# A change to a kernel

A Trainium2 kernel in raw Bass. Each change is traced through the code before it is run; then its result is given, and at the end why.

## The inputs

From the reference program:

~~~python
D_MODEL = 1024
BATCH = 1
SEQ = 1024
DEPTH = 1
GRID_W = 64
CTX_LEN = 256
RWKV_WIDTH = 512
RWKV_HEAD = 64
RWKV_HEADS = RWKV_WIDTH // RWKV_HEAD
DECAY_LORA = 32
AAA_LORA = 32
GATE_LORA = 96
DIFF_WIDTH = D_MODEL - RWKV_WIDTH
DIFF_HEAD = 64
DIFF_HEADS = DIFF_WIDTH // (2 * DIFF_HEAD)
D_FF = 2816
CONV_W = 3
Q_BLOCK = 128
ROPE_THETA = 10000.0
NORM_EPS = 1e-6
LN_X_EPS = 64e-5
SUBLN_EPS = 1e-5
ATTN_SCALE = DIFF_HEAD ** -0.5
RWKV_SPLITS = (RWKV_WIDTH, 2 * RWKV_WIDTH, 3 * RWKV_WIDTH,
               3 * RWKV_WIDTH + DECAY_LORA, 3 * RWKV_WIDTH + DECAY_LORA + AAA_LORA)
RWKV_COLS = 3 * RWKV_WIDTH + DECAY_LORA + AAA_LORA + GATE_LORA
DIFF_QK = DIFF_HEADS * 2 * DIFF_HEAD
DIFF_V = DIFF_HEADS * 2 * DIFF_HEAD
IN_COLS = RWKV_COLS + 2 * DIFF_QK + DIFF_V
N_META = 16
FOURIER_GROUPS = 4
FOURIER_GROUP_DIM = 128
FOURIER_WIDTH = FOURIER_GROUPS * FOURIER_GROUP_DIM
CONV_HEADS = 8
CONV_HEAD_DIM = 64
CONV_WIDTH = CONV_HEADS * CONV_HEAD_DIM
CONV_TAPS = 3
def setup_inputs(seed=0):
    out = dict(first_inputs(seed))
    for name, value in second_inputs(seed + 1).items():
        if name != "x":
            out[name + "_2"] = value
    return out
def setup_inputs(seed=0):
    import zlib
    import numpy as np
    out = dict(_drawn_inputs(seed))
    spreads = {}
    factors = {'w2_fwd': 5.618,
     'a0_fwd': 8.0,
     'w2_bwd': 6.193,
     'a0_bwd': 8.0,
     'ln_x_w': 11.568,
     'ln_x_b': 29.327,
     'lam_q2': 7.03,
     'subln_w': 8.343,
     'ffn_conv_b': 3.419,
     'b_gates_2': 8.0,
     'conv_b_mix_2': 8.0,
     'g_mix_post_2': 3.672,
     'g_ffn_pre_2': 3.297,
     'conv_b_ffn_2': 7.119,
     'g_ffn_post_2': 16.993,
     'r_k': 3.762,
     'lam_k1': 2.829}
    for name, (base, spread) in spreads.items():
        noise = np.random.default_rng([zlib.crc32(name.encode()), seed]).standard_normal(out[name].shape)
        drawn = base * np.exp(spread * noise) if base else spread * noise
        out[name] = jnp.asarray(drawn.astype(out[name].dtype))
    for name, factor in factors.items():
        out[name] = (out[name] * factor).astype(out[name].dtype)
    return out
~~~

## The kernel

This version passes the check below. Parts that the changes do not touch are left out, as marked.

~~~python
import math
from contextlib import ExitStack, contextmanager
import numpy as np
import concourse.bass as bass
from concourse import mybir
ALU = mybir.AluOpType
ACT = mybir.ActivationFunctionType
AX = mybir.AxisListType
F32 = mybir.dt.float32
F32R = mybir.dt.float32r
P = 128
D = 1024
KD = D // P
SEQ = 1024
CTX = 256
ALL = CTX + SEQ
# ... lines 17 to 24 left out
PAIRS = RW // P
HEADS = 4
RWKV_COLS = 1696
CH = 64
NB = 4
BT = CH * NB
GRID_W = 64
KEYT = ALL // P
EM = math.exp(-0.5)
class Kit:
    def sem(self, name):
# ... lines 36 to 41 stand in the diff
            yield block
        if self.taken:
            nc.clear_and_free_semaphores(self.taken)
            nc.all_engine_barrier()
        self.taken = []
# ... lines 47 to 70 left out
    at, col, placed = 0, {}, []
    for name, src, n in rows:
# ... lines 73 to 81 left out
    def at(name, cols, offset, dt=F32, parts=P):
        n = int(np.prod(cols))
        k.top = max(k.top, offset + 4 * n)
        return nc.alloc_sbuf_tensor_at(name, [parts] + list(cols), dt, offset=base + offset)
    k.at = at
# ... lines 87 to 108 left out
    k.xs = [at(f"xs{s}", [1296], 32768 + 5184 * s) for s in range(2)]
# ... lines 110 to 119 left out
    for kk in range(KD):
        last = nc.tensor.matmul(k.psum[0:2, bank, :], k.silu_c[:, kk, :], w[:, kk, :],
                                start=(kk == 0), stop=(kk == KD - 1))
# ... lines 123 to 125 left out
        last = nc.tensor.matmul(k.psum[:, bank, c0 + 2 * j:c0 + 2 * j + 2], row[0:2, j * P:(j + 1) * P],
                                k.ident[0:2, 0:2], start=True, stop=True)
# ... lines 128 to 130 left out
class Front:
# ... lines 132 to 134 left out
        sem, at = k.sem, k.at
        self.nc, self.k = nc, k
        ins = k.ins
# ... lines 138 to 167 left out
    def load_tile(self, sp, n):
        src, r, at = self.tiles[n]
# ... lines 170 to 173 left out
        sp.dma_start(self.rows[j][:, :], src[r:r + P, :]).then_inc(self.row_landed[j], 16)
# ... lines 175 to 178 left out
    def sync(self, sp, first_weights):
# ... lines 180 to 183 left out
        for name, src, n, at in self.early:
            sp.dma_start(self.stage[at:at + n, 0, :], src).then_inc(self.early_landed, 16)
# ... lines 186 to 192 left out
        sp.dma_start(*tiles_of(k.x_dram, k.xT[:, :, CTX:ALL])).then_inc(self.x_stored, 16)
        for dst, src in ((k.halves, k.ins["halves_k"]), (k.id64, k.ins["id64_k"])):
            sp.dma_start(dst[:, :], src).then_inc(self.tables, 16)
        sp.wait_ge(self.summed, 4)
    def gpsimd(self, pool):
# ... lines 198 to 203 left out
        for name, src, n, at in self.late:
            pool.dma_start(self.stage[at % P:at % P + n, at // P, :], src).then_inc(self.late_landed, 16)
# ... lines 206 to 213 left out
        for kk in range(KD):
# ... lines 215 to 272 left out
    def scalar_late(self, act):
        nc, k = self.nc, self.k
        act.wait_ge(self.mod_kept, 5)
        for kk in range(KD):
# ... lines 277 to 282 left out
            nc.scalar.activation(k.h_hi[:, kk, :], self.hat(kk, 0, ALL), ACT.Copy).then_inc(self.high, 1)
    def vector_early(self, dve):
# ... lines 285 to 308 left out
        for kk in range(KD):
            nc.vector.tensor_tensor(self.hat(kk, 0, ALL), k.xT[:, kk, :], acc(k, 0, ALL), ALU.mult).then_inc(self.hatted, 1)
# ... lines 311 to 324 left out
        for c0, c1, gain, shift in self.sides(kk):
# ... lines 326 to 332 left out
    def vector_late(self, dve):
        nc, k = self.nc, self.k
        self.shift(dve, 0)
        for kk in range(KD):
# ... lines 337 to 340 left out
        cols = self.k.n_batches * P
# ... lines 342 to 350 left out
STEPS = 5 * PAIRS
FIRST_STEP = 5
# ... lines 353 to 358 left out
def projection_memory(nc, k):
    low, high = 43136, 186496
    k.set = [k.at(f"step_set{s}", [4, 512], low + 8192 * s) for s in range(2)]
    k.bon = [k.at(f"bonus_part{s}", [512], low + 16384 + 2048 * s) for s in range(2)]
    k.kx = [k.at(f"k_in{s}", [ALL], low + 20480 + 5120 * s) for s in range(2)]
    k.rr = k.at("r_in", [ALL], low + 30720)
# ... lines 365 to 373 left out
    k.lo_tmp = k.at("lora_low", [ALL], low + 30720)
    k.cos, k.sin = k.at("rope_cos", [SEQ], high), k.at("rope_sin", [SEQ], high + 4096)
    k.qk_hi = k.at("qk_hi", [ALL], high + 8192, F32R)
    k.qk_lo = k.at("qk_lo", [ALL], high + 13312, F32R)
    k.sqk = [k.at(f"k_squares{c}", [512], (high + 18432, high + 20480, 14336)[c]) for c in range(3)]
    k.kkp = k.at("kk_part", [512], high + 22528)
# ... lines 380 to 388 stand in the diff
    every = [(0, 512), (512, 512), (1024, 256)]
    tokens_first = [(CTX, 512), (CTX + 512, 512), (0, CTX)]
# ... lines 391 to 397 stand in the diff
    z_done, z_kept, a_done, a_kept = (sem(f"in_{n}") for n in ("z_done", "z_kept", "a_done", "a_kept"))
    gate_done, gate_kept, gate_stored = sem("in_gate_done"), sem("in_gate_kept"), [sem(f"in_gate_stored{s}") for s in range(2)]
    sq_ready, sums_done, sums_kept = (sem(f"in_{n}") for n in ("sq_ready", "sums_done", "sums_kept"))
    rep_ready, norm_done, kk_ready = (sem(f"in_{n}") for n in ("rep_ready", "norm_done", "kk_ready"))
    factor_ready, cum_done, exps_done, prod_done = (sem(f"in_{n}") for n in ("factor_ready", "cum_done", "exps_done", "prod_done"))
# ... lines 403 to 416 stand in the diff
    ropes_upto = lambda n: sum(1 for m in range(n + 1) if roped(m))
    v_stores_upto = lambda n: 16 * sum(1 for m in range(n % 2, n + 1, 2) if kind(m) == "V")
    at_tile_of = {t: n for n, t in enumerate(IN_TILES)}
    step_dmas = lambda g: 16 * sum(2 if m % 5 == 0 else 1 for m in range(g % 2, g + 1, 2))
# ... lines 421 to 423 left out
    segments = ((0, CTX, 0), (CTX, SEQ, CTX + 1))
    dest = lambda n: {"g": k.kx[1], "l": k.vv, "k": k.kx[IN_TILES[n][1] % 2], "r": k.rr, "v": k.vv}[kind(n)]
    conv_row = lambda n: {"g": 0, "l": 12, "r": 0, "k": 4, "v": 8}[kind(n)] + IN_TILES[n][1]
    for_scalar, for_vector = k.psum[:, 6, :], k.psum[:, 7, :]
# ... lines 428 to 433 stand in the diff
            def weights(n):
                c = w_cols(n)
# ... lines 436 to 439 left out
                sp.dma_start(k.gate_dram[i // 2][:, (i % 2) * 512:(i % 2) * 512 + 512], k.bon[i % 2][:, :]).then_inc(gate_stored[i % 2], 16)
            def store_step(g):
# ... lines 442 to 448 stand in the diff
            def store_centred(p, c):
                c0, m = PARTS[c]
                sp.wait_ge(centred, 3 * p + c + 1)
                sp.dma_start(k.vc_dram[p][:, c0:c0 + m], k.vst[:, 0:m]).then_inc(centred_stored, 16)
            def store_tile(n):
                h, m = IN_TILES[n][1], width(n)
                if kind(n) == "V":
                    sp.wait_ge(acc_read, n + 1)
                    sp.dma_start(k.v_dram[h], k.xs[n % 2][:, 0:ALL]).then_inc(v_stored[n % 2], 16)
                elif roped(n):
                    to = k.q_dram if kind(n) == "q" else k.k_dram
# ... lines 460 to 471 stand in the diff
                    store_bonus(p, 1)
                if not is_conv(n):
# ... lines 474 to 481 left out
            for n in range(TOTAL + 1):
                if n + 2 < TOTAL:
                    sp.wait_ge(w_low, n + 2)
# ... lines 485 to 497 stand in the diff
            for d, name in enumerate(("fwd", "bwd")):
# ... lines 499 to 504 left out
        def _(pe):
            mm = nc.tensor.matmul
# ... lines 507 to 528 left out
            def learning(g):
# ... lines 530 to 534 left out
                last.then_inc(a_done, 1)
                asked["a"] += 1
            def gate(i):
                p, half = divmod(i, 2)
                scalar_bank_free()
                if i == 0:
                    pe.wait_ge(consts, 1)
# ... lines 542 to 564 left out
            def mean(p, c):
# ... lines 566 to 568 left out
                mm(for_vector[:, 0:m], k.halves[:, :], k.vv[:, c0:c0 + m], start=True, stop=True).then_inc(mean_done, 1)
                asked["mean"] += 1
            def bonus(p, c):
                vector_bank_free()
                pe.wait_ge(bonus_in, 2 * p + c)
                mm(for_vector[:, :], k.halves[:, :], k.bon[c - 1][:, :], start=True, stop=True).then_inc(bonus_done, 1)
# ... lines 575 to 608 left out
            for n in range(1, TOTAL):
# ... lines 610 to 613 left out
                if n >= 2:
                    pe.wait_ge(acc_read, n - 1)
# ... lines 616 to 628 left out
        def _(act):
# ... lines 630 to 634 left out
            def xs_free(n):
# ... lines 636 to 638 left out
                if n >= 2 and kind(n - 2) == "V":
                    act.wait_ge(v_stored[n % 2], v_stores_upto(n - 2))
            def take_tile(n):
# ... lines 642 to 648 stand in the diff
                elif roped(n):
                    for j in range(4):
                        last = nc.scalar.activation(k.xs[s][quarters[j ^ 1], 0:SEQ], tokens(s)[quarters[j], :], ACT.Copy)
                    if kind(n) == "K":
                        act.wait_ge(worked, worked_upto(n - 1))
                        if kind(n - 1) == "V":
                            act.wait_ge(v_stored[(n - 1) % 2], v_stores_upto(n - 1))
                        last = nc.scalar.activation(k.xs[1 - s][:, SEQ:ALL], k.psum[:, 3 * s + 2, 0:CTX], ACT.Copy)
                    last.then_inc(turned, 1)
                else:
                    nc.scalar.activation(k.xs[s][:, 0:SEQ], tokens(s), ACT.Copy)
                    nc.scalar.activation(k.xs[s][:, SEQ:ALL], k.psum[:, 3 * s + 2, 0:CTX], ACT.Copy).then_inc(acc_read, 1)
            def rope_high(n):
                i = ropes_upto(n)
                act.wait_ge(rotated, i)
                if i > 1:
                    act.wait_ge(qk_stored, 32 * (i - 1))
                nc.scalar.activation(k.qk_hi[:, 0:width(n)], k.xs[1 - n % 2][:, 0:width(n)], ACT.Copy,
                                     scale=-0.125 if kind(n) == "q" else 1.0).then_inc(high, 1)
            def keep_rates(g):
                p, _, subs = step_subs(g)
                if g >= 2:
                    act.wait_ge(step_stored[g % 2], step_dmas(g - 2))
# ... lines 672 to 676 left out
            def keep_learning(g):
                p, c, subs = step_subs(g)
                act.wait_ge(a_done, g + 1)
# ... lines 680 to 684 left out
                if c and subs[0][0] == 0:
                    if p:
                        act.wait_ge(bonus_stored[c - 1], 16 * p)
# ... lines 688 to 726 left out
            for n in range(TOTAL):
# ... lines 728 to 732 left out
                if n == 0:
# ... lines 734 to 737 left out
                    nc.scalar.activation(k.kx[1][:, CTX:ALL], k.kx[1][:, CTX:ALL], ACT.Sigmoid).then_inc(gate_in, 1)
# ... lines 739 to 767 left out
        def _(dve):
            tt, stt = nc.vector.tensor_tensor, nc.vector.scalar_tensor_tensor
            def weight_low(n):
                dve.wait_ge(w_high, n + 1)
                tt(k.w_lo[:, n % 2, :], k.w_raw[:, 0, :], k.w_hi[:, n % 2, :].bitcast(F32), ALU.subtract).then_inc(w_low, 1)
            def repeat(p, c):
# ... lines 774 to 779 left out
                nc.vector.tensor_copy(k.rep[:, 0:m].rearrange("p (a b) -> p a b", b=CH),
                                      inv.unsqueeze(2).to_broadcast([P, m // CH, CH])).then_inc(rep_ready, 1)
# ... lines 782 to 805 left out
            def products(g):
                p, c, subs = step_subs(g)
                s = k.set[g % 2]
                kx, rr, kk = k.kx[p % 2], k.rr, k.kkp
# ... lines 810 to 827 left out
                if both:
                    tt(t, t, rr[:, c0:c0 + m], ALU.mult).then_inc(bonus_in, 1)
                dve.drain()
                for d, c0, m, o in subs:
                    q, dec = s[:, 2, o:o + m], s[:, 3, o:o + m]
                    if d == 0:
                        tt(q[:, 1:m], kk[:, 1:m], dec[:, 0:m - 1], ALU.mult)
                    else:
                        tt(q[:, 0:m - 1], kk[:, 0:m - 1], dec[:, 1:m], ALU.mult)
# ... lines 837 to 844 stand in the diff
                dve.wait_ge(bonus_done, 2 * p + c)
                stt(out=k.bon[c - 1][:, :], in0=for_vector[:, :], scalar=0.5, in1=k.vv[:, c0:c0 + m],
                    op0=ALU.mult, op1=ALU.mult).then_inc(bonus_kept, 1)
            def centre(p, c):
                c0, m = PARTS[c]
                dve.wait_ge(mean_done, 3 * p + c + 1)
                if 3 * p + c:
                    dve.wait_ge(centred_stored, 16 * (3 * p + c))
                stt(out=k.vst[:, 0:m], in0=for_vector[:, 0:m], scalar=-1.0 / CH, in1=k.vv[:, c0:c0 + m],
                    op0=ALU.mult, op1=ALU.add).then_inc(centred, 1)
            def conv(n):
# ... lines 856 to 859 left out
                dve.wait_ge(acc_read, n + 1)
                for c in (0, 1 + CTX, 2 + ALL):
                    nc.vector.memset(k.xs[s][:, c:c + 1], 0.0)
                if IN_TILES[n] == ("r", 0):
# ... lines 864 to 874 stand in the diff
                dve.drain()
            def rotate(n):
                s, i = n % 2, ropes_upto(n)
                turn, rot = k.xs[s][:, 0:SEQ], k.xs[1 - s][:, 0:SEQ]
                if i == 1:
                    dve.wait_ge(tables, 32)
                if kind(n - 1) == "V":
                    dve.wait_ge(v_stored[1 - s], v_stores_upto(n - 1))
# ... lines 883 to 885 left out
                tt(rot, tokens(s), k.cos[:, :], ALU.mult).then_inc(acc_read, 1)
                dve.drain()
                tt(rot, rot, turn, ALU.add).then_inc(rotated, 1)
# ... lines 889 to 902 left out
            nc.vector.memset(k.keep[:, 0:512:CH], 0.0).then_inc(consts, 1)
            for n in range(TOTAL):
# ... lines 905 to 938 left out
                if n == 3:
                    dve.wait_ge(lora_high, 1)
                    tt(k.lo_tmp[0:32, :], k.vv[0:32, :], k.lz[0:32, :].bitcast(F32), ALU.subtract)
                    tt(k.lo_tmp[32:64, :], k.vv[32:64, :], k.la[32:64, :].bitcast(F32), ALU.subtract).then_inc(lora_low, 1)
# ... lines 943 to 956 left out
    ins = k.ins
# ... lines 958 to 964 left out
class Direction:
    def __init__(self, u, kb, qv, m1, e, tt, x, w1, yg, h):
        self.u, self.kb, self.qv = u, kb, qv
        self.m1, self.e = m1, e
        self.tt, self.x = tt, x
        self.w1 = w1
        self.yg, self.h = yg, h
MOD_LATER = 32
MOD_COLS = 1024
def rwkv_memory(nc, k):
    k.ym_at = 180032
# ... lines 976 to 998 stand in the diff
    k.dir = [half(d) for d in range(2)]
    assert o[0] <= k.ym_at, o[0]
def head_sums(nc, k, bank, src, c0, tiles):
    for t in range(tiles):
        last = nc.tensor.matmul(k.psum[:, bank, 2 * t:2 * t + 2], src[:, c0 + t * P:c0 + (t + 1) * P],
# ... lines 1004 to 1006 left out
def rwkv(nc, k):
    rwkv_memory(nc, k)
    sem = k.sem
    U = CH * 4
    Q = 5
    sides = lambda e: slice(64 * e, 64 * e + 64)
    chunks = lambda x: x.rearrange("p (c n) -> p c n", c=NB)
    start_col = lambda q, d: 0 if q == 0 else (q * BT if d == 0 else (Q - q) * BT)
    G = Q * PAIRS
    pair = lambda g: divmod(g, Q)
    y_index = lambda g: (Q - 1) * (g // Q) + g % Q - 1
    chunk = lambda j, d: j if d == 0 else NB - 1 - j
    level_bank = [k.psum[:, d, :] for d in range(2)]
    h_bank = [k.psum[:, 2 + d, :] for d in range(2)]
    y_bank = k.psum[:, 4, :]
    pool_bank = lambda n: k.psum[:, 5 + n % 3, :]
    n_of = lambda q, item: ITEMS * q + item
    mod_cols = 16 * P
# ... lines 1025 to 1033 stand in the diff
    mod_added, mod_done = sem("scan_mod_added"), sem("scan_mod_done")
    cleared = sem("scan_cleared")
# ... lines 1036 to 1044 left out
    with k.stage(nc) as block:
        @block.sync
        def _(sp):
            def unit(g):
                p, q = pair(g)
# ... lines 1050 to 1066 stand in the diff
            for g in range(3, G):
                for d in range(2):
                    sp.wait_ge(g_kept[d], g - 2)
                unit(g)
# ... lines 1071 to 1081 left out
        def _(pool):
            for i in range(4 * KD):
# ... lines 1084 to 1087 left out
                pool.dma_start(k.mod_w[i % 3][:, :], w_mod[:, kk, c:c + MOD_COLS]).then_inc(mod_landed[i % 3], 16)
        @block.tensor
        def _(pe):
            mm = nc.tensor.matmul
# ... lines 1092 to 1113 left out
            def wide(q, d, e):
                s, v = k.dir[d], sides(e)
                u = s.u[q % 3]
                n = n_of(q, 4 * d + 2 + e)
                out = pool_bank(n)
# ... lines 1119 to 1126 stand in the diff
                n = n_of(q, 8 + d)
                out = pool_bank(n)
# ... lines 1129 to 1131 left out
                for c in range(NB):
# ... lines 1133 to 1163 left out
            def solve(q, d):
# ... lines 1165 to 1167 left out
                for c in range(NB):
                    for h in range(2):
                        u, e = sides(h), 1 - h
                        last = mm(b[u, c * P:(c + 1) * P], s.tt[u, 1 + q % 2, c, :], s.e[q % 2][u, c, 2 + e:5:2 - e, :],
                                  start=True, stop=True)
                last.then_inc(w_done[d], 1)
            def gather(q, d):
                s, b = k.dir[d], level_bank[d]
                pe.wait_ge(w_kept[d], q + 1)
# ... lines 1177 to 1183 stand in the diff
            def own(q, d):
                s, m1, turned = k.dir[d], k.dir[d].m1[q % 2], k.dir[d].e[q % 2]
                pe.wait_ge(w_kept[d], q + 1)
                if q:
                    pe.wait_ge(h_kept[d], NB * q)
                for j in range(NB):
# ... lines 1190 to 1204 left out
            def chain(q, j):
                for d in range(2):
# ... lines 1207 to 1211 left out
                    if q or j:
                        pe.wait_ge(h_kept[d], NB * q + j)
# ... lines 1214 to 1285 left out
            for half in range(2):
                scales(PAIRS - 1, half, level_bank[half])
        @block.vector
        def _(dve):
            def keep_wide(q, d, e):
                n = n_of(q, 4 * d + 2 + e)
# ... lines 1292 to 1300 stand in the diff
                dve.drain()
                for e in range(2):
                    u = sides(1 - e)
                    nc.vector.tensor_tensor(s.tt[u, 1 + q % 2], s.m1[q % 2][u, :, e, 0:CH],
                                            k.maskl[d][u, 0, :].unsqueeze(1).to_broadcast([64, NB, CH]), ALU.mult)
            def add_eye(q, d):
                s = k.dir[d]
# ... lines 1308 to 1310 left out
            def turn_first(q, d):
                s = k.dir[d]
                dve.drain()
                nc.vector.transpose(s.tt[:, 0].rearrange("p c n -> p (c n)"),
                                    s.tt[:, 1 + q % 2].rearrange("p c n -> p (c n)")).then_inc(t_ready[d], 1)
# ... lines 1316 to 1320 left out
            def update(q, d, level):
# ... lines 1322 to 1324 left out
                nc.vector.tensor_tensor(new, new, level_bank[d][:, BT:2 * BT], ALU.subtract).then_inc(u_kept[d], 1)
                if level < 4:
                    dve.drain()
                    nc.vector.transpose(flat[:, 1 + q % 2], new).then_inc(t_turned[d], 1)
            def keep_g(q, d):
# ... lines 1330 to 1336 stand in the diff
            def mod_add(i):
                b, kk = divmod(i, KD)
                out = k.mod_sum[:, b * MOD_COLS:(b + 1) * MOD_COLS]
                dve.wait_ge(mod_landed[i % 3], 16 * (i // 3) + 16)
                if kk == 0:
                    nc.vector.tensor_scalar(out, k.mod_w[i % 3][:, :], k.silu_c[:, kk, 0:1], None,
# ... lines 1343 to 1354 left out
            def repeat_inverse(f):
# ... lines 1356 to 1358 left out
                nc.vector.tensor_copy(k.spread[:, :].rearrange("p (a b) -> p a b", b=CH),
                                      stat[:, 32:48].unsqueeze(2).to_broadcast([P, 16, CH])).then_inc(fin_rep, 1)
# ... lines 1361 to 1373 left out
            nc.vector.memset(k.zero[:, :], 0.0).then_inc(cleared, 1)
            dve.wait_ge(consts, 64)
# ... lines 1376 to 1433 left out
        def _(act):
            def keep_late(q, d, e):
                n = n_of(q, 4 * d + e)
                act.wait_ge(late_done, 4 * q + 2 * d + e + 1)
                if q > 1 and e == 0:
                    act.wait_ge(h_done[d], NB * (q - 2) + 1)
# ... lines 1440 to 1442 left out
            def keep_start(q, d):
                s, out = k.dir[d], pool_bank(n_of(q, 8 + d))
                act.wait_ge(s_done, 2 * q + d + 1)
                nc.scalar.activation(s.e[q % 2][:, :, 4, :], chunks(out[:, 0:BT]), ACT.Copy).then_inc(s_kept, 1)
# ... lines 1447 to 1455 left out
            def keep_h(q, j):
                p, part = pair(q)
                for d in range(2):
                    c = chunk(j, d)
                    end = start_col(part, d) // CH + c
                    act.wait_ge(h_done[d], NB * q + j + 1)
                    nc.scalar.activation(k.dir[d].h[:, (j + 1) % NB, :], h_bank[d][:, j * CH:(j + 1) * CH], ACT.Copy,
                                         scale=k.dec[:, p, d, end:end + 1]).then_inc(h_kept[d], 1)
                if j == NB - 1 and part:
# ... lines 1465 to 1467 left out
                    for d in range(2):
                        y = (k.ym[:, p, :], k.yb)[d]
                        nc.scalar.activation(y[:, start_col(part, d) - CTX:start_col(part, d) - CTX + BT],
                                             y_bank[:, d * BT:(d + 1) * BT], ACT.Copy).then_inc(y_kept, 1)
# ... lines 1472 to 1477 left out
            def stage_unit(q, d):
                s = k.dir[d]
                u, kb, qv = s.u[q % 3], s.kb[q % 2], s.qv[q % 2]
                twice = lambda x: chunks(x).unsqueeze(2).to_broadcast([P, NB, 2, CH])
                act.wait_ge(landed[d][q % 3], 32 * (q // 3 + 1))
# ... lines 1483 to 1487 left out
                nc.scalar.activation(qv[:, :, 1, :], chunks(u[:, 2, :]), ACT.Copy).then_inc(staged[d], 1)
# ... lines 1489 to 1532 left out
    def at(name, cols, dt=F32):
        t = k.at(name, cols, o[0], dt)
        o[0] += (4 * int(np.prod(cols)) + 31) // 32 * 32
        return t
# ... lines 1537 to 1567 left out
def attention(nc, k):
    sem = k.sem
    ins = k.ins
# ... lines 1571 to 1585 left out
    with k.stage(nc) as block:
# ... lines 1587 to 1737 left out
        def _(dve):
# ... lines 1739 to 1798 left out
            for b in range(TILES // 4):
                n = slice(4 * b, 4 * b + 4)
                nc.vector.tensor_tensor(k.osb[:, n, :], k.osb[:, n, :],
                                        k.rms[:, 2, n].unsqueeze(2).to_broadcast([P, 4, P]), ALU.mult).then_inc(o_scaled, 1)
# ... lines 1803 to 1822 left out
PART = 256
# ... lines 1824 to 1828 left out
        self.w_low, self.acc_done, self.acc_read, self.worked = w_low, acc_done, acc_read, worked
class Down:
    def __init__(self, nc, k, name, w, split_at, gain_post, x_dram, x_at, first_slot):
        sem = k.sem
        self.nc, self.k, self.w, self.gain_post = nc, k, w.rearrange("(k p) n -> p k n", p=P), gain_post
        self.x_dram, self.x_at = x_dram, x_at
        self.landed = [sem(f"{name}_w_landed{s}") for s in range(3)]
# ... lines 1836 to 1849 left out
        at = [split_at, split_at + 2048] + [146432 + 2048 * j for j in range(4)] + [32768 + 2048 * j for j in range(3)]
        pair = [[k.at(f"{name}_g{part}{j}", [PART], a + 1024 * q, F32R) for q, part in enumerate(("hi", "lo"))]
# ... lines 1852 to 1855 left out
    def cols(self, p):
# ... lines 1857 to 1886 left out
    def load(self, sp, i):
# ... lines 1888 to 1893 left out
        sp.dma_start(self.raw[self.slot(i)], self.weight(i)).then_inc(self.landed[self.slot(i)], 16)
    def high(self, act, i):
        s, w = self.slot(i), self.depth(i) * P
        act.wait_ge(self.landed[s], 16 * self.nth(i))
# ... lines 1898 to 1910 left out
        last = self.nc.vector.tensor_tensor(self.lo[s][:, 0:w], self.raw[s][:, 0:w], self.hi[s][:, 0:w].bitcast(F32),
                                            ALU.subtract)
# ... lines 1913 to 2006 left out
        at = self.x_at + p * PART
        pool.dma_start(self.row(p, "x", kk % 4), self.x_dram[kk][:, at:at + PART]).then_inc(self.x_landed[kk % 4], 16)
    def tensor_step(self, pe, i):
# ... lines 2010 to 2012 left out
        if i == 0:
            pe.wait_ge(self.up.acc_read, self.up.jobs - 1)
        elif n == 0:
            if p == 1:
                pe.wait_ge(self.up.acc_read, self.up.jobs)
# ... lines 2018 to 2070 left out
class DownToMerge(Down):
# ... lines 2072 to 2076 left out
    def __init__(self, nc, k, name, w, split_at, gain_post, x_dram, x_at, first_slot):
        super().__init__(nc, k, name, w, split_at, gain_post, x_dram, x_at, first_slot)
        sem = k.sem
# ... lines 2080 to 2083 left out
        self.meta = {n: sem(f"{name}_meta_{n}") for n in ("landed", "turned", "kept", "squared", "summed", "meaned",
# ... lines 2085 to 2095 left out
        at = k.at
# ... lines 2097 to 2114 left out
        self.c_in, self.prod = at("gate_c", [PAD2], T), at("c_times_v", [PAD2 + 2], T + 4192)
# ... lines 2116 to 2132 left out
        kind, m = self.job(i - DOWN_STEPS)
        if kind in ("fourier", "conv"):
            return (self.w_fourier if kind == "fourier" else self.w_conv)[:, :, m * P:(m + 1) * P]
        FW = 512
        at = {"u": 0, "U": 0, "c": FW, "b": 2 * FW, "v": 3 * FW, "gate0": 4 * FW, "gate1": 4 * FW + D}[kind] + m * P
        return self.w_in[:, :, at:at + P]
    def load(self, sp, i):
# ... lines 2140 to 2143 left out
        sp.dma_start(self.raw[s][:, 0:kt * P].rearrange("p (k n) -> p k n", n=P),
                     self.weight(i)).then_inc(self.landed[s], 16)
# ... lines 2146 to 2388 left out
    def pieces(self, kind):
# ... lines 2390 to 2596 left out
        self.stored = [k.sem(f"{name}_stored{s}") for s in range(2)]
        self.stored_end = k.sem(f"{name}_stored_from_sync")
        self.x_last, self.x_turned, self.x_kept = (k.sem(f"{name}_last_x_{n}") for n in ("landed", "turned", "kept"))
# ... lines 2600 to 2603 left out
    last = SEQ // PART - 1
# ... lines 2605 to 2650 left out
        for kk in range(KD):
# ... lines 2652 to 2675 left out
        for kk in range(4 * half, 4 * half + 4):
# ... lines 2677 to 2717 left out
        at = p * PART + t * P
# ... lines 2719 to 2795 left out
def mixer_out_to_ffn(nc, k, name, spec):
    sem = k.sem
    hs, y, a_hi, a_lo, h_hi, h_lo = spec["halves"], spec["y"], spec["a_hi"], spec["a_lo"], spec["h_hi"], spec["h_lo"]
    x_dram, before, after = spec["x_dram"], spec.get("before"), spec["after"]
# ... lines 2800 to 2808 left out
    UNITS = 2 * KD
# ... lines 2810 to 2812 left out
    STEPS = UNITS + len(jobs)
    unit = lambda i: (i // KD, i % KD)
# ... lines 2815 to 2824 left out
    w_high, w_low, acc_done, acc_read = (sem(f"{name}_{n}") for n in ("w_high", "w_low", "acc_done", "acc_read"))
# ... lines 2826 to 2833 left out
    after.up = Up(STEPS, len(jobs), w_low, acc_done, acc_read, worked)
# ... lines 2835 to 2845 left out
    def sync(sp):
        for i in range(STEPS):
# ... lines 2848 to 2851 left out
            if i < UNITS:
                src = w_out[:, :, unit(i)[1] * P:unit(i)[1] * P + P]
            else:
                c = col(job(i)[0])
                src = w_up[:, :, c:c + P]
# ... lines 2857 to 3145 left out
    ins = k.ins
    col = lambda n: k.prm[:, k.col[n]:k.col[n] + KD]
    ffn_memory(nc, k)
    at, half = k.at, SEQ // 2
# ... lines 3150 to 3203 left out
    ins = k.ins
    at, n0, n1 = k.at, 460, L2 - 460
# ... lines 3206 to 3229 left out
def program(nc, ins, out):
    k = Kit()
    k.ins = ins
    with ExitStack() as ctx:
        k.nc, k.taken = nc, []
# ... lines 3235 to 3238 left out
        k.op_dram = nc.dram_tensor("rw_operands", [PAIRS, 2, P, 4, ALL], F32, kind="Internal").ap()
        k.vc_dram = nc.dram_tensor("rw_values", [PAIRS, P, ALL], F32, kind="Internal").ap()
# ... lines 3241 to 3292 left out
def kernel(**inputs):
# ... lines 3294 to 3296 left out
    arrays, ins = {}, {}
# ... lines 3298 to 3300 left out
        ins[name] = nc.dram_tensor(f"in_{name}", a.shape, mybir.dt.from_np(a.dtype), kind="ExternalInput").ap()
    out = nc.dram_tensor("out", (1, SEQ, D), F32, kind="ExternalOutput").ap()
    program(nc, ins, out)
    got = run_bass_kernel_spmd(nc, [arrays], core_ids=[0])
    return got.results[0]["out"]
~~~

## The check

Each version is built for the chip and then run in the instruction-level simulator with its race detector on. The run must end, and the outputs must be finite and agree with the reference within bounds. A version can fail by a data race, a semaphore race, a deadlock, NaN or inf, wrong values, a read of memory that it has not written, or a refusal by the build. The simulator fills memory that was never written with NaN and refuses most reads of bytes that still belong to an earlier tile. The race detector takes semaphore waits and drains, with what follows from them, as order. Queue order serves between TensorE's matmuls and transposes, except in the row-tile case below; on another engine it does not order a compute instruction's write after an earlier compute instruction's read, whatever the distance. It also counts as data races, when nothing orders them, two engines on one PSUM bank and 32-partition quadrant, reads included; two matmuls from different row tiles of one tiling mode into one bank and quadrant; and two Pool instructions in which different Q7 cores both read or both write the same 16 partitions, the cores being counted from each operand's start partition. A wait on an engine's compute instruction covers its earlier compute instructions. Most reads of SBUF or PSUM bytes last written under another tensor's name are refused, padding included.

## Change 1, to the kernel above

~~~diff
--- before.py
+++ after.py
@@ -36,6 +36,8 @@
         s = self.nc.alloc_semaphore(name)
         self.taken.append(s)
         return s
+    def carried(self, name):
+        return self.nc.alloc_semaphore(name)
     @contextmanager
     def stage(self, nc):
         with nc.Block() as block:
@@ -380,9 +382,18 @@
     k.dec = k.at("chunk_decay", [PAIRS, 2, ALL // CH], high + 24576)
     k.omk = k.at("one_minus_k_a", [PAIRS], high + 25216)
     k.rep = k.at("inverse_norms", [512], 12288)
+def first_unit_memory(nc, k):
+    o = k.unit_at = 84096
+    k.unit_first = [k.at(f"unit_first_{d}", [5, BT], o + 20 * BT * d) for d in range(2)]
+    o += 40 * BT
+    k.mask = [k.at(f"mask{d}", [2, P], o + 8 * P * d) for d in range(2)]
+    o += 16 * P
+    k.maskl = [k.at(f"mask_levels{d}", [6, CH], o + 24 * CH * d) for d in range(2)]
+    k.unit_end = o + 48 * CH
 def in_projection(nc, k):
     front = Front(nc, k)
     projection_memory(nc, k)
+    first_unit_memory(nc, k)
     sem = k.sem
     TOTAL = len(IN_TILES)
     w_in = k.ins["w_in"][0].rearrange("(k p) n -> p k n", p=P)
@@ -391,7 +402,9 @@
     w_landed, w_high, w_low = sem("in_w_landed"), sem("in_w_high"), sem("in_w_low")
     acc_done, acc_read, worked = sem("in_acc_done"), sem("in_acc_read"), sem("in_worked")
     tables, turned, rotated, high = (sem(f"in_{n}") for n in ("tables", "turned", "rotated", "high"))
-    qk_stored, v_stored = sem("in_qk_stored"), [sem(f"in_v_stored{s}") for s in range(2)]
+    qk_stored, v_stored = k.carried("in_qk_stored"), [k.carried(f"in_v_stored{s}") for s in range(2)]
+    k.unit_landed = [k.carried(f"scan_unit_landed{d}_0") for d in range(2)]
+    k.consts_landed = k.carried("scan_consts_landed")
     raw_landed, g2_landed, consts = sem("in_raw_landed"), sem("in_g2_landed"), sem("in_consts")
     lw_high, lw_low = sem("in_lora_w_high"), sem("in_lora_w_low")
     lora_high, lora_low, lora_ready, gate_in = (sem(f"in_{n}") for n in ("lora_high", "lora_low", "lora_ready", "gate_in"))
@@ -403,14 +416,16 @@
     step_stored = [sem(f"in_step_stored{s}") for s in range(2)]
     mean_done, centred, centred_stored = (sem(f"in_{n}") for n in ("mean_done", "centred", "centred_stored"))
     bonus_in, bonus_done, bonus_kept = (sem(f"in_{n}") for n in ("bonus_in", "bonus_done", "bonus_kept"))
-    bonus_stored = [sem(f"in_bonus_stored{s}") for s in range(2)]
+    bonus_stored = [k.carried(f"in_bonus_stored{s}") for s in range(2)]
     kind = lambda n: IN_TILES[n][0]
     roped = lambda n: kind(n) in "qK"
     is_conv = lambda n: kind(n) in "glkrv"
     first_col = {"g": 1568, "l": 1536, "r": 0, "k": RW, "v": 2 * RW, "q": RWKV_COLS, "K": RWKV_COLS + RW,
                  "V": RWKV_COLS + 2 * RW}
     w_cols = lambda n: first_col[kind(n)] + P * IN_TILES[n][1]
-    pieces = lambda n: every if is_conv(n) else tokens_first[0:2] if kind(n) == "q" else tokens_first
+    no_ctx = lambda n: kind(n) in "gr"
+    pieces = lambda n: tokens_first[0:2] if kind(n) in "grq" else every if is_conv(n) else tokens_first
+    segments_of = lambda n: segments[1:] if no_ctx(n) else segments
     width = lambda n: SEQ if kind(n) == "q" else ALL
     tokens = lambda s: k.psum[:, 3 * s:3 * s + 2, :].rearrange("p a b -> p (a b)")
     worked_upto = lambda n: sum(1 for m in range(n + 1) if kind(m) != "V")
@@ -428,6 +443,9 @@
     stat = k.stat[:, :, :].rearrange("p a b -> p (a b)")
     prm = lambda n, p: rows_of(k, n, p)
     pair_step = lambda n: divmod(n - FIRST_STEP, 5)
+    k.late_stores = [(qk_stored, 32 * ropes_upto(TOTAL - 1))]
+    for s in range(2):
+        k.late_stores += [(v_stored[s], v_stores_upto(TOTAL - 2 + s)), (bonus_stored[s], 16 * PAIRS)]
     with k.stage(nc) as block:
         @block.sync
         def _(sp):
@@ -442,7 +460,9 @@
                 p, c, subs = step_subs(g)
                 sp.wait_ge(prod_done, g + 1)
                 for d, c0, m, o in subs:
-                    sp.dma_start(k.op_dram[p, d][:, :, c0:c0 + m], k.set[g % 2][:, :, o:o + m]).then_inc(step_stored[g % 2], 16)
+                    planes = 4 if c else 3
+                    sp.dma_start(k.op_dram[p, d][:, 0:planes, c0:c0 + m],
+                                 k.set[g % 2][:, 0:planes, o:o + m]).then_inc(step_stored[g % 2], 16)
             def store_bonus(p, c):
                 sp.wait_ge(bonus_kept, 2 * p + c)
                 sp.dma_start(k.bonus_dram[p][:, (c - 1) * 512:c * 512], k.bon[c - 1][:, :]).then_inc(bonus_stored[c - 1], 16)
@@ -460,12 +480,24 @@
                     sp.wait_ge(worked, worked_upto(n))
                     sp.dma_start(to[0, h], k.qk_hi[:, 0:m].bitcast(F32)).then_inc(qk_stored, 16)
                     sp.dma_start(to[1, h], k.qk_lo[:, 0:m].bitcast(F32)).then_inc(qk_stored, 16)
+            def first_unit():
+                sp.wait_ge(a_done, STEPS)
+                sp.wait_ge(step_stored[0], step_dmas(0))
+                sp.wait_ge(centred_stored, 16)
+                for d in range(2):
+                    sp.dma_start(k.unit_first[d][:, 0:3, :], k.op_dram[0, d][:, 0:3, 0:BT]).then_inc(k.unit_landed[d], 16)
+                    sp.dma_start(k.unit_first[d][:, 4, :], k.vc_dram[0][:, 0:BT]).then_inc(k.unit_landed[d], 16)
+                for d in range(2):
+                    sp.dma_start(k.mask[d][:, :, :], k.ins["mask_k"][d]).then_inc(k.consts_landed, 16)
+                    sp.dma_start(k.maskl[d][:, :, :], k.ins["levels_k"][d]).then_inc(k.consts_landed, 16)
             def stores(n):
                 p, s = pair_step(n)
                 for i in gates_first.get(n, ()) + gates_later.get(n, ()):
                     store_gate(i)
                 if 0 <= n - FIRST_STEP < STEPS:
                     store_step(n - FIRST_STEP)
+                if n - FIRST_STEP == STEPS - 1:
+                    first_unit()
                 if p >= 1 and s == 0:
                     store_bonus(p - 1, 2)
                 if 0 <= p < PAIRS and s == 3:
@@ -485,13 +517,10 @@
                     weights(n + 2)
                 if n >= 1:
                     stores(n - 1)
-            sp.wait_ge(qk_stored, 32 * ropes_upto(TOTAL - 1))
             sp.wait_ge(centred_stored, 16 * 3 * PAIRS)
             for s in range(2):
-                sp.wait_ge(v_stored[s], v_stores_upto(TOTAL - 2 + s))
                 sp.wait_ge(gate_stored[s], 16 * PAIRS)
                 sp.wait_ge(step_stored[s], step_dmas(STEPS - 2 + s))
-                sp.wait_ge(bonus_stored[s], 16 * PAIRS)
         @block.gpsimd
         def _(pool):
             front.gpsimd(pool)
@@ -642,7 +671,9 @@
                 s = n % 2
                 xs_free(n)
                 act.wait_ge(acc_done, n + 1)
-                if is_conv(n):
+                if no_ctx(n):
+                    nc.scalar.activation(k.xs[s][:, 2 + CTX:2 + ALL], tokens(s), ACT.Copy).then_inc(acc_read, 1)
+                elif is_conv(n):
                     nc.scalar.activation(k.xs[s][:, 1:1 + CTX], acc(k, s, CTX), ACT.Copy)
                     nc.scalar.activation(k.xs[s][:, 2 + CTX:2 + ALL], acc(k, s, ALL)[:, CTX:ALL],
                                          ACT.Copy).then_inc(acc_read, 1)
@@ -837,8 +868,9 @@
                 dve.drain()
                 for d, c0, m, o in subs:
                     e = 0 if d == 0 else CH - 1
-                    nc.vector.tensor_copy(s[:, 2, o + e:o + m:CH], kk[:, e:m:CH])
-                    last = tt(s[:, 3, o:o + m], rr[:, c0:c0 + m], s[:, 3, o:o + m], ALU.mult)
+                    last = nc.vector.tensor_copy(s[:, 2, o + e:o + m:CH], kk[:, e:m:CH])
+                    if c:
+                        last = tt(s[:, 3, o:o + m], rr[:, c0:c0 + m], s[:, 3, o:o + m], ALU.mult)
                 last.then_inc(prod_done, 1)
             def keep_bonus(p, c):
                 c0, m = PARTS[c]
@@ -864,11 +896,11 @@
                     dve.wait_ge(lora_ready, 1)
                 if IN_TILES[n] == ("k", 1):
                     dve.wait_ge(gate_done, 2 * PAIRS)
-                for c, m, x in segments:
+                for c, m, x in segments_of(n):
                     nc.vector.tensor_scalar(u[:, c:c + m], k.xs[s][:, x + 1:x + 1 + m], tap[1], None, ALU.mult)
                 for j in (0, 2):
                     dve.drain()
-                    for c, m, x in segments:
+                    for c, m, x in segments_of(n):
                         last = stt(out=u[:, c:c + m], in0=k.xs[s][:, x + j:x + j + m], scalar=tap[j], in1=u[:, c:c + m],
                                    op0=ALU.mult, op1=ALU.add)
                 last.then_inc(worked, 1)
@@ -976,23 +1008,25 @@
     attention_memory(nc, k)
     o = [k.loaded_first]
     def at(name, cols, dt=F32):
+        n = (4 * int(np.prod(cols)) + 31) // 32 * 32
+        if o[0] < k.unit_end and o[0] + n > k.unit_at:
+            o[0] = k.unit_end
         t = k.at(name, cols, o[0], dt)
-        o[0] += (4 * int(np.prod(cols)) + 31) // 32 * 32
+        o[0] += n
         return t
     k.ym = k.at("mixed", [KD, SEQ], k.ym_at)
-    k.mask = [at(f"mask{d}", [2, P]) for d in range(2)]
-    k.maskl = [at(f"mask_levels{d}", [6, CH]) for d in range(2)]
-    k.zero = at("zero", [CH])
     later = k.ym_at + 4 * PAIRS * SEQ
     k.yb, k.bonus_in, k.gate_in = (k.at(n, [SEQ], later + 4096 * j) for j, n in enumerate(("y_backward", "bonus_in", "gate_in")))
+    k.mod_sum = at("mod_sum", [MOD_LATER * P])
+    k.mod_w = [at(f"mod_w{s}", [MOD_COLS]) for s in range(3)]
     k.ysq = at("y_squares", [SEQ])
     k.spread = k.ysq
-    k.mod_sum = at("mod_sum", [MOD_LATER * P])
-    k.mod_w = [at(f"mod_w{s}", [MOD_COLS]) for s in range(3)]
+    units = [[k.unit_first[d]] + [at(f"unit_{d}_{u}", [5, BT]) for u in (1, 2)] for d in range(2)]
+    k.zero = at("zero", [CH])
     def half(d):
         def many(n, cols, count=2):
             return [at(f"{n}_{d}_{u}", cols) for u in range(count)]
-        return Direction(u=many("unit", [5, BT], 3), kb=many("kb", [NB, 3, CH]),
+        return Direction(u=units[d], kb=many("kb", [NB, 3, CH]),
                          qv=many("qv", [NB, 3, CH]), m1=many("m1", [NB, 2, P]), e=many("turned", [NB, 5, CH]),
                          yg=many("yg", [2, NB, CH]), tt=at(f"tt_{d}", [3, NB, CH]), x=k.at(f"x_{d}", [NB, CH], later + 12288 + 1024 * d),
                          h=at(f"h_{d}", [NB, CH]), w1=at(f"w1_{d}", [NB, CH]))
@@ -1025,9 +1059,10 @@
     w_mod = k.ins["w_mod"][0].rearrange("(k p) n -> p k n", p=P)
     stat = k.stat[:, :, :].rearrange("p a b -> p (a b)")
     two = lambda name: [sem(f"scan_{name}{d}") for d in range(2)]
-    landed = [[sem(f"scan_unit_landed{d}_{b}") for b in range(3)] for d in range(2)]
+    landed = [[k.unit_landed[d]] + [sem(f"scan_unit_landed{d}_{b}") for b in (1, 2)] for d in range(2)]
     staged = two("staged")
-    consts = sem("scan_consts_landed")
+    consts = k.consts_landed
+    k.taken += k.unit_landed + [consts] + [s for s, _ in k.late_stores]
     extras_landed = sem("scan_bonus_gate_landed")
     head_landed = sem("scan_first_head_landed")
     mod_landed = [sem(f"scan_mod_landed{s}") for s in range(3)]
@@ -1050,17 +1085,16 @@
                 for d in range(2):
                     cols = slice(start_col(q, d), start_col(q, d) + BT)
                     u, src, got = k.dir[d].u[g % 3], k.op_dram[p, d], landed[d][g % 3]
-                    sp.dma_start(u[:, 0:4, :], src[:, :, cols]).then_inc(got, 16)
+                    planes = 4 if q else 3
+                    sp.dma_start(u[:, 0:planes, :], src[:, 0:planes, cols]).then_inc(got, 16)
                     sp.dma_start(u[:, 4, :], k.vc_dram[p][:, cols]).then_inc(got, 16)
             def extras(p):
                 if p:
                     sp.wait_ge(fin_out, p)
                 sp.dma_start(k.bonus_in[:, :], k.bonus_dram[p]).then_inc(extras_landed, 16)
                 sp.dma_start(k.gate_in[:, :], k.gate_dram[p]).then_inc(extras_landed, 16)
-            unit(0)
-            for d in range(2):
-                sp.dma_start(k.mask[d][:, :, :], k.ins["mask_k"][d]).then_inc(consts, 16)
-                sp.dma_start(k.maskl[d][:, :, :], k.ins["levels_k"][d]).then_inc(consts, 16)
+            for stored, count in k.late_stores:
+                sp.wait_ge(stored, count)
             unit(1)
             unit(2)
             extras(0)
@@ -1119,8 +1153,10 @@
                 pool_free(n)
                 for c in range(NB):
                     cols = slice(c * CH, (c + 1) * CH)
-                    last = mm(out[:, c * P:(c + 1) * P], s.kb[q % 2][v, c, e:e + 2, :].rearrange("p a n -> p (a n)"),
-                              u[v, 2:4, cols], start=True, stop=True)
+                    right = u[v, 2:4, cols] if pair(q)[1] else u[v, 2, cols]
+                    w = P if pair(q)[1] else CH
+                    last = mm(out[:, c * P:c * P + w], s.kb[q % 2][v, c, e:e + 2, :].rearrange("p a n -> p (a n)"),
+                              right, start=True, stop=True)
                 last.then_inc(wide_done, 1)
             def start(q, d):
                 s = k.dir[d]
@@ -1177,7 +1213,8 @@
                 for c in range(NB):
                     for e in range(2):
                         v, u = sides(e), sides(1 - e)
-                        mm(b[v, c * CH:(c + 1) * CH], s.w1[u, c, :], s.m1[q % 2][u, c, e, CH:P], start=True, stop=True)
+                        if pair(q)[1]:
+                            mm(b[v, c * CH:(c + 1) * CH], s.w1[u, c, :], s.m1[q % 2][u, c, e, CH:P], start=True, stop=True)
                         last = mm(b[v, BT + c * CH:BT + (c + 1) * CH], s.w1[u, c, :], s.e[q % 2][u, c, e, :],
                                   start=True, stop=True)
                 last.then_inc(g_done[d], 1)
@@ -1292,9 +1329,10 @@
                 dve.wait_ge(wide_done, 4 * q + 2 * d + e + 1)
                 if q > 1 and e == 0:
                     dve.wait_ge(h_done[d], NB * (q - 2) + 1)
-                nc.vector.tensor_tensor(k.dir[d].m1[q % 2][:, :, e, :],
-                                        pool_bank(n).rearrange("p (c n) -> p c n", c=NB),
-                                        k.mask[d][:, e, :].unsqueeze(1).to_broadcast([P, NB, P]),
+                w = P if pair(q)[1] else CH
+                nc.vector.tensor_tensor(k.dir[d].m1[q % 2][:, :, e, 0:w],
+                                        pool_bank(n).rearrange("p (c n) -> p c n", c=NB)[:, :, 0:w],
+                                        k.mask[d][:, e, 0:w].unsqueeze(1).to_broadcast([P, NB, w]),
                                         ALU.mult).then_inc(wide_kept, 1)
             def first_blocks(q, d):
                 s = k.dir[d]
@@ -1330,7 +1368,8 @@
                 s = k.dir[d]
                 yg = s.yg[q % 2]
                 dve.wait_ge(g_done[d], q + 1)
-                nc.vector.tensor_tensor(yg[:, 0], chunks(level_bank[d][:, 0:BT]), chunks(s.u[q % 3][:, 3, :]), ALU.add)
+                if pair(q)[1]:
+                    nc.vector.tensor_tensor(yg[:, 0], chunks(level_bank[d][:, 0:BT]), chunks(s.u[q % 3][:, 3, :]), ALU.add)
                 nc.vector.tensor_tensor(yg[:, 1], chunks(level_bank[d][:, BT:2 * BT]),
                                         k.id64[:, :].unsqueeze(1).to_broadcast([P, NB, CH]),
                                         ALU.add).then_inc(g_kept[d], 1)
~~~

### Trace

Step 1, hunks in order.
- `carried` allocates a semaphore outside `taken`, so the stage end does not clear it.
- `first_unit_memory` places `unit_first_d`, `mask`, `maskl` from byte 84096.
- `qk_stored`, `v_stored`, `bonus_stored`, `unit_landed`, `consts_landed` become carried.
- Tiles g and r drop the context: `pieces`, `segments_of`, the `take_tile` copy and `conv` change.
- `late_stores` lists the final counts.
- `store_step` stores 3 planes when c is 0; `products` skips plane 3 there.
- `first_unit` loads the scan's first unit and masks from sync; end-of-stage waits move.
- `rwkv_memory` skips the reserved range and reorders buffers.
- Scan: `unit`, `wide`, `gather`, `keep_wide`, `keep_g` use half width for part 0; sync waits on `late_stores` first.

Step 2, carried semaphores. Could they be cleared too early, or never? The projection clears only `self.taken`, which lacks them. In `rwkv`, `k.taken += k.unit_landed + [consts] + [s for s, _ in k.late_stores]` holds 2 + 1 + 5 distinct semaphores, cleared at the scan's end. Sync waits the full count of each late store. `landed[d][0]` starts at 32 from two DMAs, matching `32 * (q // 3 + 1)` for q = 0; q = 3 asks 64 and `unit(3)` adds 32. `consts` gets 4 × 16, matching `dve.wait_ge(consts, 64)`. The counts agree.

Step 3, space for the first unit. 40 × 256 = 10240 bytes, masks 2048, levels 3072: range 84096 to 99456, 15360 bytes. The projection buffers with printed addresses counted from `low` end before that: sets 43136 to 59520, `bon` to 63616, `kx` to 73856, `rr` to 78976. The tenants of 84096 onward stand in left-out lines. The gap of three 5120-byte rows suits the low-rank operands, and `sp.wait_ge(a_done, STEPS)` waits for the last matmul of the twentieth learning step and everything earlier on the tensor queue. Which tensors sit there is not printed.

Step 4, does `first_unit` read DRAM before it is written? The loads read columns 0:256, planes 0:3. Step 0 of pair 0 stores both directions, 32 on `step_stored[0]`. Can the wait for 32 be met by later stores? `keep_rates(2)` has `act.wait_ge(step_stored[g % 2], step_dmas(g - 2))`, so step 2's set is produced, and stored, only after 32 arrived; later increments come after. `centred_stored` of 16 is likewise serial, since `centre` waits `16 * (3 * p + c)` before rewriting `vst`. `start_col(0, d)` is 0 for both directions, so the columns are right. The call falls in `stores(24)`, after `store_step(19)` waited for `prod_done` 20; no later instruction of sync is needed for that, so no cycle appears.

Step 5, g and r without context. Pieces (256,512) and (768,512) take two banks, which `tokens(s)` reads as 1024 columns, provided the tensor loop numbers banks by piece; the code of tile 0 (g) is left out. The copy lands at `xs[2+CTX:2+ALL]`. `conv` with segment (256, 1024, 257) reads columns 257 to 1282: the zeros at 257 and 1282, the data between. Columns 1 to 256 are not read. Does anything read `rr[:, 0:256]`? `tt(s[:, 3...], rr...)` is now under `if c`; the bonus product is under `if both`, and `bonus_in` counts 2p + c for c of 1 and 2, so that one is a token step. The gate's Sigmoid reads `kx[1][:, CTX:ALL]`. The printed readers all avoid the unwritten part.

Step 6, `products` with c = 0. `last` is now the `tensor_copy` of the second direction, and the increment covers earlier vector instructions. Plane 3 still holds decays needed by `q`, but the store takes `0:planes` with 3. Step 0 has two DMAs, as `step_dmas` counts.

Step 7, half width in the scan. In part 0, `wide` writes columns c·128 to c·128 + 64 from `u[v, 2, cols]`; plane 2 was the first half of the old `u[v, 2:4, cols]`, so positions hold. `keep_wide` reads the same `0:w` columns and fills `m1[..., 0:64]`. `first_blocks` reads `0:CH` only. `gather` and `keep_g` guard the `CH:P` half and plane 3. `last` in `gather` is still assigned each trip. `stage_unit` copies `u[:, 2, :]`; its other source lines, and parts of `own` and `chain`, are left out. `y_index` counts only parts 1 to 4, and `keep_h` keeps y only `and part`, which fits y being produced for those parts alone.

Step 8, scan space. mod_sum 16384, mod_w 12288, y_squares 4096, units 20480, zero 256, two halves of 6144 + 6144 + 8192 + 10240 + 4096 + 3072 + 1024 + 1024 = 39936: 133376 in all. With the reserved 15360 that is 148736, the same as before (5120 of masks and two units moved). The limit 180032 bounds `loaded_first` by 31296. A start of 30848 would make the units end exactly at 84096, zero jump to 99456, and the end be 179584. The start itself is left out; a start of 30849 to 31296 would overrun.

Step 9, do new scan buffers overwrite sources of stores still in flight? With that start, mod_sum covers 30848 to 47232 (over `xs`), mod_w 47232 to 59520 (over the sets, whose stores sync still awaits), y_squares 59520 to 63616 (exactly `bon`), units 63616 to 84096 (over `kx`, `rr` and what follows). Units 1 and 2 are loaded after the late waits. y_squares serves the finish, after unit 1. qk_hi and qk_lo occupy 194688 to 204928; `ym` pair 3, `yb`, `bonus_in` and the start of `gate_in` lie there. The first y of `yb` comes at q = 1, whose unit lands after the late waits, and `extras` follows them on sync.

Step 10, mod_sum over `xs`. `mod_add(0)` writes 30848 to 34944, touching `xs[0]`. A V tile in `xs[0]` at n = 24 followed by a roped tile is waited for by the vector engine itself: `dve.wait_ge(v_stored[1 - s], v_stores_upto(n - 1))`. A V at n = 25 sits in `xs[1]`, 37952 to 43136, reached first by block b = 1, i = 8. Whether `mod_add(8)` comes after unit 1 landed depends on left-out lines; eight earlier additions make that likely. The suspicion stays partly open.

Step 11, forecast. No printed line fails. The remaining risks are the overlap of mod_sum with a late V store, the unseen tenants at 84096, and unseen readers of plane 3. The riskiest new access is the load into `unit_first` during projection, closed by `sp.wait_ge(a_done, STEPS)`. The forecast is a pass.

Verdict before the run: it passes the check (chance of passing: 73 in 100).

### Result

The version passed the check. It also gave the right result on a Trainium2 chip.

## Why change 1 passed

A near version produced NaN or inf:

~~~text
NonfiniteError: rw_operands has 32768 nan elements, 25%
~~~

From that version to this one:

~~~diff
--- before.py
+++ after.py
@@ -486,5 +486,5 @@
                 sp.wait_ge(centred_stored, 16)
                 for d in range(2):
-                    sp.dma_start(k.unit_first[d][:, 0:4, :], k.op_dram[0, d][:, :, 0:BT]).then_inc(k.unit_landed[d], 16)
+                    sp.dma_start(k.unit_first[d][:, 0:3, :], k.op_dram[0, d][:, 0:3, 0:BT]).then_inc(k.unit_landed[d], 16)
                     sp.dma_start(k.unit_first[d][:, 4, :], k.vc_dram[0][:, 0:BT]).then_inc(k.unit_landed[d], 16)
                 for d in range(2):
~~~

The scan's first unit has no use for plane 3. The new `store_step` takes `planes = 4 if c else 3`, so for the first part it stores only planes 0 to 2 of columns 0:256 in `rw_operands`. Plane 3 of those columns is never written, and the simulator fills unwritten memory with NaN. Every reader of that block must therefore stop at plane 2.

The early load does so with `k.op_dram[0, d][:, 0:3, 0:BT]`. For later pairs, `planes = 4 if q else 3` in `unit` does the same. Inside the scan, `wide` takes `u[v, 2, cols]`, and `keep_g` skips `s.u[q % 3][:, 3, :]` when `pair(q)[1]` is 0.

The near version differs only in loading `0:4` and all planes. One such load covers 128 × 4 × 256 = 131072 elements. One plane is 128 × 256 = 32768, exactly 25%, as the message says. The message names no instruction; the load into `unit_first` is the one that differs.

The deciding rule comes from the check: unwritten memory holds NaN, and a DMA load that reads it as float32 fails. On a chip the bytes would be whatever was left there. By the printed users nothing consumes plane 3 of part 0, so harm there is unlikely (not run).

The trace in hindsight. The forecast was right. Step 4 decided the point that the near version breaks, "planes 0:3", together with step 6, where "the store takes `0:planes` with 3"; step 7 followed the same narrowing through the scan. The recount agrees: 133376 + 15360 = 148736, and 180032 − 148736 = 31296.

Step 3 rested on left-out tenants of 84096, steps 8 to 10 on an assumed start of 30848, and step 7 on unseen lines of `stage_unit`, `own` and `chain`. The pass settles for the run made that the space suffices and that no race was reported there, including the doubt about `mod_sum` over `xs`; the actual start remains unprinted.

To carry over. When a store drops a plane that later work no longer uses, check each load of that DRAM block, including one moved to an earlier stage, for the same plane count.
